# Two-layer network of feed-forward blocks and an attention, LRU and S5 mixer

A Trainium2 kernel in Tile, and a series of changes to it. Each change is traced through the code, then its result is given.

Each layer runs an FFN, a mixer with attention, LRU and S5 branches, and a second FFN over 640 tokens. Weight slabs arrive by DMA, are split into a high and a low part by ScalarE and VectorE, and each product with them is three matmuls into a one-bank `mm` tile. In `ffn` the generator `plain` makes 22 hidden tile pairs, which the down projection consumes in the phases that `PHASES` lists, with partial sums kept in a `big` tile or sent to DRAM through `put`. Preparation of the S5 tables and of part of the modulation columns runs as background steps, called by `plain` at numbered slots, two per hidden tile pair. Tiles come from pools with a fixed number of slots per tag, and data dependencies and slot releases order the engines.

## The inputs

The reference program's inputs, by name, type and shape:

~~~text
x_prompt: float32 [1, 128, 1024]
x_sample: float32 [1, 512, 1024]
c: float32 [1, 1024]
cache_k: float32 [1, 2, 128, 2, 64]
cache_v: float32 [1, 2, 128, 2, 64]
state_lru: float32 [1, 2, 2, 512]
state_ssm: float32 [1, 2, 2, 2, 32, 64]
c_ctx: float32 [1024]
w_mod: float32 [2, 1024, 9216]
b_mod: float32 [2, 9216]
g_pre: float32 [2, 3, 1024]
g_post: float32 [2, 3, 1024]
w_ffn_gate: float32 [2, 2, 1024, 2816]
w_ffn_up: float32 [2, 2, 1024, 2816]
w_ffn_down: float32 [2, 2, 2816, 1024]
w_in: float32 [2, 1024, 5376]
w_conv: float32 [2, 4, 512]
b_conv: float32 [2, 512]
w_lru_a: float32 [2, 2, 8, 64, 64]
b_lru_a: float32 [2, 2, 512]
w_lru_x: float32 [2, 2, 8, 64, 64]
b_lru_x: float32 [2, 2, 512]
lru_lambda: float32 [2, 2, 512]
s5_lambda_re: float32 [2, 2, 32, 64]
s5_lambda_im: float32 [2, 2, 32, 64]
s5_log_step: float32 [2, 2, 32]
s5_b_re: float32 [2, 2, 32, 64, 16]
s5_b_im: float32 [2, 2, 32, 64, 16]
s5_c_re: float32 [2, 2, 32, 16, 64]
s5_c_im: float32 [2, 2, 32, 16, 64]
s5_d: float32 [2, 512]
w_glu: float32 [2, 512, 2048]
attn_sink: float32 [2, 8]
w_o_lru: float32 [2, 512, 1024]
w_o_attn: float32 [2, 512, 1024]
w_out: float32 [2, 1024, 1024]
~~~

## The kernel

This version passes the check below. Parts that the changes do not touch are left out, as marked.

~~~python
import math
from contextlib import ExitStack
import numpy as np
import concourse.bass as bass
import concourse.tile as tile
from concourse import mybir
F32 = mybir.dt.float32
F32R = mybir.dt.float32r
BF16 = mybir.dt.bfloat16
AF = mybir.ActivationFunctionType
ALU = mybir.AluOpType
AX = mybir.AxisListType
P = 128
D = 1024
KC = 8
L = 2
T = 640
NT = 5
FF = 2816
NJ = 22
PHASES = {(0, 0): (6, 8, 8), (0, 1): (6, 8, 8), (1, 0): (11, 11), (1, 1): (11, 11)}
PAIRED = ()
TH = 320
TA = 384
TB = 256
EPS = 1e-6
class Builder:
    def __init__(self, ctx, tc, A, O, dbg=None, stop=None):
        self.tc, self.nc, self.A, self.O = tc, tc.nc, A, O
        self.dbg, self.stop = dbg, stop
        pool = lambda name, bufs, space=None: ctx.enter_context(
            tc.tile_pool(name=name, bufs=bufs, space=space) if space else tc.tile_pool(name=name, bufs=bufs))
        self.cp = pool("cp", 1)
        self.pp = pool("pp", 22)
        self.wp = pool("wp", 7)
        self.big = pool("big", 1)
        self.xp = pool("xp", 2)
        self.rawp = pool("rawp", 2)
        self.hlp = pool("hlp", 6)
        self.tmp = pool("tmp", 3)
        self.bg = pool("bg", 2)
        self.sm = pool("sm", 4)
# ... lines 43 to 45 left out
    def nm(self, s):
        self.uid += 1
        return f"{s}_{self.uid}"
    def P_(self, dt=F32, shape=None):
        return self.pp.tile(shape or [P, T], dt, tag="P", name=self.nm("P"))
    def W_(self):
        return self.wp.tile([P, 2560], F32, tag="W", name=self.nm("W"))
    def S_(self, n=1, dt=F32):
        return self.sm.tile([P, n], dt, tag=f"s{n}", name=self.nm("s"))
    def mm(self):
        return self.psm.tile([P, 512], F32, tag="mm", name=self.nm("mm"))
    def tr(self):
        return self.mm()
    def slab(self, src, after=()):
        nc = self.nc
        raw = self.rawp.tile([P, 1024], F32, tag="raw", name=self.nm("raw"))
        self.last_slab = nc.sync.dma_start(raw, src)
        out = []
        with ExitStack() as st:
            for x in after:
                st.enter_context(self.tc.issue_after(x.ins))
            for i in range(2):
                out.append(self.parts(raw[:, i * 512:(i + 1) * 512]))
        return out
    def parts(self, src):
        if self.spare:
            hi, lo = self.spare.pop(0)
        else:
            hi = self.hlp.tile([P, 512], F32R, tag="whi", name=self.nm("whi"))
            lo = self.hlp.tile([P, 512], F32R, tag="wlo", name=self.nm("wlo"))
        self.split(hi, lo, src)
        return hi, lo
    def mm3(self, ps, whi, wlo, ahi, alo, first, last):
        nc = self.nc
        nc.tensor.matmul(ps, whi, ahi, start=first, stop=False)
        nc.tensor.matmul(ps, whi, alo, start=False, stop=False)
        nc.tensor.matmul(ps, wlo, ahi, start=False, stop=last)
    def split(self, hi, lo, src, scale=None):
        nc = self.nc
        if scale is None:
            nc.scalar.copy(hi, src)
            return nc.vector.tensor_tensor(lo, src, hi.bitcast(F32), ALU.subtract)
        else:
            nc.scalar.mul(hi, src, scale)
            nc.vector.scalar_tensor_tensor(out=lo, in0=src, scalar=scale, in1=hi.bitcast(F32),
                                           op0=ALU.mult, op1=ALU.subtract)
    def silu_rows(self):
        nc = self.nc
        w = self.cp.tile([P, 2, 1024], F32, name="srows")
        for ci, name in enumerate(("c_ctx", "c")):
            for h in range(2):
# ... lines 97 to 99 left out
                t = self.tmp.tile([P, 512], F32, tag="tmp", name=self.nm("tmp"))
# ... lines 101 to 104 left out
    def mod_init(self):
        nc = self.nc
        self.mod = {}
        for l in range(L):
            b = self.cp.tile([P, 72], F32, name=f"bmod{l}")
            nc.sync.dma_start(b, self.A["b_mod"][l])
            gp = self.cp.tile([P, 24], F32, name=f"gpre{l}")
            nc.sync.dma_start(gp, self.A["g_pre"][l])
            gq = self.cp.tile([P, 24], F32, name=f"gpost{l}")
            nc.sync.dma_start(gq, self.A["g_post"][l])
            m = self.cp.tile([P, 2, 72], F32, name=f"mod{l}")
            self.mod[l] = dict(b=b, gpre=gp, gpost=gq, mm=m, m=[m[:, c] for c in range(2)])
    def first_norm(self):
# ... lines 118 to 121 left out
        xs = [self.xp.tile([P, 1024], F32, tag="x", name=self.nm("x")) for _ in range(2)] + \
            [self.bg.tile([P, 1024], F32, tag="bg", name=self.nm("x")) for _ in range(2)] + \
# ... lines 124 to 126 left out
        def load_x(t):
            nc.sync.dma_start(xs[t], A["x_all"][t])
        def load_mod():
            i = len(mods)
            if i % 4 < 2:
                w = self.W_()[:, :2048]
            elif i % 4 == 2:
                self.wbig = self.big.tile([P, 5120], F32, tag="big", name=self.nm("wmod"))
                w = self.wbig[:, :2048]
            else:
                w = self.wbig[:, 2048:4096]
            nc.sync.dma_start(w, A["w_mod0"][i])
            mods.append(w.rearrange("p (k c) -> p k c", k=KC))
        def load_slab():
            i = len(slabs)
            slabs.append(self.slab(A["w_up" if i == 1 else "w_gate"][0, 0, i // 2]))
# ... lines 143 to 145 left out
        sc = self.sm.tile([P, 2, 8, 2], F32, tag="sc", name="sc", bufs=1)
# ... lines 147 to 151 left out
        scb = self.tmp.tile([P, 8, 2, 16], F32, tag="tmp", name="scb")
        v.tensor_copy(scb, sc[:, 1].unsqueeze(3).to_broadcast([P, 8, 2, 16]))
        def take(t):
            x = xs[t]
            ss = self.S_()
            nc.scalar.activation(junk, x, AF.Square, scale=1.0 / 32.0, accum_out=ss)
            v.tensor_scalar(x, x, self.rstd(ss), None, ALU.mult)
            for q in range(2):
                ps = self.tr()
                for i in range(4):
                    nc.tensor.transpose(ps[:, i * P:(i + 1) * P], x[:, (4 * q + i) * P:(4 * q + i + 1) * P], self.ident)
                for i in range(4):
                    (nc.scalar.copy if i % 2 else v.tensor_copy)(xT[4 * q + i][:, t * P:(t + 1) * P], ps[:, i * P:(i + 1) * P])
        def block(kb):
# ... lines 166 to 171 left out
            r = self.tmp.tile([P, 512], F32, tag="tmp", name=self.nm("r"))
# ... lines 173 to 189 left out
            else:
                v.tensor_tensor(lo, xT[kb], hi.bitcast(F32), ALU.subtract)
        def product(kb):
            for (y, (c0, n)), ps in acc.items():
                whi, wlo = slabs[y][kb // 4]
                cs = slice(kb % 4 * P, kb % 4 * P + P)
                self.mm3(ps[:, :n], whi[:, cs], wlo[:, cs], hT[kb][0][:, c0:c0 + n], hT[kb][1][:, c0:c0 + n],
                         kb == 0, kb == KC - 1)
# ... lines 198 to 208 left out
    FP = (2, 4, 6)
    ORDER = "x3 s x4 c w s w s w w w w w w".split()
    def mod_tile(self, l, col, rows):
        nc = self.nc
        w = self.bg.tile([P, 1024], F32, tag="bg", name=self.nm("wmod"))
        nc.sync.dma_start(w, self.A["w_mod"][l, col])
        m = self.mod[l]["mm"][:, :, col]
        for c in range(2):
            jk = self.tmp.tile([P, 1024], BF16, tag="tmp", name=self.nm("junk"))
            nc.vector.scalar_tensor_tensor(out=jk, in0=w, scalar=1.0, in1=rows[:, c], op0=ALU.mult, op1=ALU.mult,
                                           accum_out=m[:, c:c + 1])
        nc.vector.tensor_tensor(m, m, self.mod[l]["b"][:, col:col + 1].to_broadcast([P, 2]), ALU.add)
    def rows(self, pg, f, pn):
        nc, v = self.nc, self.nc.vector
        s = self.tmp.tile([P, 512], F32, tag="tmp", name=self.nm("rows"))[:, :16]
# ... lines 224 to 228 left out
        if pn:
            l, ph = pn
            a = self.sm.tile([P, 2, 8], F32, tag="acol", name=self.nm("acol"), bufs=2)
# ... lines 232 to 238 left out
        g = self.tmp.tile([32, P], F32, tag="tmp", name=self.nm("grow"))
        nc.scalar.copy(g[:16], ps[:16, :P])
        d = self.dr.tile([2, 1024], F32, tag=self.nm("gd"), name=self.nm("gd"))
# ... lines 242 to 249 left out
    def rstd(self, ss, ss2=None):
        nc = self.nc
        ms = self.S_()
        if ss2 is None:
            nc.vector.tensor_scalar(ms, ss, EPS, None, ALU.add)
        else:
            nc.vector.tensor_scalar(ms, ss, ss2, EPS, ALU.add, ALU.add)
        rs = self.S_()
        self.last_n = nc.gpsimd.tensor_tensor(rs, ms, self.mhalf, ALU.pow)
        return rs
    def prenorm(self, t, x, R, hT):
        nc, v = self.nc, self.nc.vector
        n = self.bg.tile([P, 1024], F32, tag="bg", name=self.nm("n"))
# ... lines 263 to 266 left out
        def turn():
            self.turn(t, n, R, hT)
# ... lines 269 to 297 left out
    PIECES = {0: [(0, 128, 0, 0)], 1: [(0, 128, 0, 128)], 2: [(0, 64, 0, 256), (64, 64, 1, 0)],
              3: [(0, 128, 1, 64)], 4: [(0, 128, 1, 192)]}
    def combine(self, hT, hs, half, cs):
        nc, v, g = self.nc, self.nc.vector, self.nc.gpsimd
        T = {k: (z[:, 0, :, cs], z[:, 1, :, cs]) for k, z in hT.t.items()}
# ... lines 303 to 307 left out
        tl = lambda: self.tmp.tile([P, 512], F32, tag="tmp", name=self.nm("tc"))[:, :4 * n].rearrange("p (k t) -> p k t", k=4)
# ... lines 309 to 320 left out
        return self.split(*T["T4"], t1)
    def flush(self):
        late, self.late = self.late, []
        for f in late:
            f()
    def new_hT(self, paired=False):
        class H(list):
            pass
        if paired:
            h = H()
            h.t = {k: self.wp.tile([P, 2, 4, TH], F32R, tag="W", name=self.nm("h" + k))
                   for k in ("B11", "B21", "T1", "T3", "T2", "B22", "T4")}
        else:
            q = [[self.wp.tile([P, 4, T], F32R, tag="W", name=self.nm("h")) for _ in range(2)] for _ in range(2)]
# ... lines 335 to 338 left out
    def load_x(self, t, src):
        x = self.xp.tile([P, 1024], F32, tag="x", name=self.nm("x"))
        with self.tc.issue_after(self.last_slab.ins):
            self.nc.sync.dma_start(x, src)
        return x
    def post_half(self, t, nh, ps, part, R, add):
        nc, v = self.nc, self.nc.vector
        p = part[t][nh]
        g = R["G"][0 if t == 0 else 1][nh]
        ss = self.sm.tile([P, 1], F32, tag="ss", name=self.nm("ss"), bufs=12)
        if add:
            v.tensor_tensor(p, p, ps, ALU.add)
        f = p if add else ps
        nc.scalar.activation(ps if add else p, f, AF.Square, scale=1.0 / 32.0, accum_out=ss)
        v.tensor_tensor(p, f, g, ALU.mult)
        return ss
# ... lines 355 to 372 left out
    def ffn(self, l, i, hT, ph, nxt, last, first=None):
        nc, A = self.nc, self.A
        phases = PHASES[l, i]
        part = None
        dram = len(phases) > 2
        hidden = self.paired(l, i, hT) if hT.paired else self.plain(l, i, hT, first)
        it = iter(self.down_halves(l, i))
        for ch, n in enumerate(phases):
            hid = [next(hidden) for _ in range(n)]
            final = ch == len(phases) - 1
            if not dram and not final:
                part = self.new_part()
            if final:
                next(hidden, None)
                hTn = None if last else self.new_hT(nxt[1] != 1 and (nxt[0], nxt[1] // 2) in PAIRED)
                sst = [[None, None] for _ in range(NT)]
            for nh in range(2):
                ps = [self.mm() for _ in range(NT)]
                STG = self.stage(self.STG[0], hTn) if (final and nh == 1) else 0
                for jj in range(n - STG):
                    if last and final and nh == 0 and jj == 1:
                        w = self.W_()
                        self.xpre = [self.xp.tile([P, 1024], F32, tag="x", name=self.nm("x")) for _ in range(2)] + \
                            [self.bg.tile([P, 1024], F32, tag="bg", name=self.nm("x")) for _ in range(2)] + [w[:, :1024]]
                        for t in range(NT):
                            nc.sync.dma_start(self.xpre[t], self.xsrc[t])
                    if dram and final and nh == 0 and jj == 0:
                        part = self.new_part()
                        for t in range(NT):
                            nc.gpsimd.dma_start(part[t].whole, self.pd[t])
                    if final and nh == 0 and jj == 3:
                        R = self.rows((l, ph), 0.5, None if last else nxt)
                    whi, wlo = next(it)
                    for t in range(NT):
                        ts = slice(t * P, (t + 1) * P)
                        self.mm3(ps[t], hid[jj][0][:, ts], hid[jj][1][:, ts], whi, wlo, jj == 0, jj == n - 1)
                rest = self.rest(it, STG, hTn if final else None)
                for t in range(NT):
                    ts = slice(t * P, (t + 1) * P)
                    for r, (whi, wlo) in enumerate(rest):
                        jj = n - STG + r
                        self.mm3(ps[t], hid[jj][0][:, ts], hid[jj][1][:, ts], whi, wlo, jj == 0, jj == n - 1)
                    if final:
                        sst[t][nh] = self.post_half(t, nh, ps[t], part, R, True)
                        if nh == 1:
                            self.post(t, part[t], sst[t], R, hTn, last)
                    elif dram:
                        self.put(t, nh, ps[t], ch)
                    else:
                        nc.scalar.copy(part[t][nh], ps[t])
        return None if last else hTn
    def put(self, t, nh, ps, ch):
        nc = self.nc
        k = (5 * nh + t) % 4
        o = (self.xp if k % 2 else self.bg).tile([P, 512], F32, tag="x" if k % 2 else "bg", name=self.nm("put"))
        nc.scalar.copy(o, ps)
        d = self.pd[t][:, nh * 512:nh * 512 + 512]
        if ch:
            nc.gpsimd.dma_start(d, o, accum_op=ALU.add)
        else:
            nc.gpsimd.dma_start(d, o)
    def plain(self, l, i, hT, first):
        nc, A = self.nc, self.A
        ahead = None
        for j in range(NJ):
            self.background(2 * j)
            if j == 0 and first:
                wg, wu, w = first[0]
            else:
                wg = ahead[0] if ahead else self.slab(A["w_gate"][l, i, j])
                wu = self.slab(A["w_up"][l, i, j])
            hh, hl = self.P_(F32R), self.P_(F32R)
            for h in self.HALF:
                c0, n = h
                if j == 0 and first:
                    pg, pu = first[1].pop((0, h)), first[1].pop((1, h))
                    if c0 == 0:
                        ahead = w, first[1].pop((2, h))
                else:
                    if ahead and j:
                        pg, ahead = ahead[1], None
                    else:
                        pg = self.gemm_fm(wg, range(KC), hT, n, c0)
                    pu = self.gemm_fm(wu, range(KC), hT, n, c0)
                    if j == 0 and c0 == 0:
                        self.flush()
                        w = self.slab(A["w_gate"][l, i, 1], self.norm)
                        ahead = w, self.gemm_fm(w, range(KC), hT, n, c0)
                t = self.tmp.tile([P, 512], F32, tag="tmp", name=self.nm("tmp"))[:, :n]
                nc.scalar.activation(t, pg[:, :n], AF.Tanh, scale=0.5)
                nc.vector.scalar_tensor_tensor(out=t, in0=t, scalar=1.0, in1=pg[:, :n], op0=ALU.add, op1=ALU.mult)
                nc.vector.scalar_tensor_tensor(out=t, in0=t, scalar=0.5, in1=pu[:, :n], op0=ALU.mult, op1=ALU.mult)
                self.prod = self.split(hh[:, c0:c0 + n], hl[:, c0:c0 + n], t)
            self.background(2 * j + 1)
            yield hh, hl
    def stage(self, n, hT):
        return n - 1 if hT is not None and hT.paired else n
    def rest(self, it, n, hT=None):
        if n:
            if hT is not None and hT.paired:
                self.spare = [tuple(self.P_(F32R, [P, 512]) for _ in range(2)) for _ in range(n - 6)]
            else:
                w = self.wp.tile([P, 5, 512], F32R, tag="W", name=self.nm("wr"))
                self.spare = [(w[:, 2 * i], w[:, 2 * i + 1]) for i in range(n - 6)]
        return [next(it) for _ in range(n)]
    def down_halves(self, l, i):
        for s in range(NJ):
            for h in self.slab(self.A["w_down"][l, i, s]):
                yield h
    def new_part(self):
        class H(list):
            pass
        b = self.big.tile([P, 5120], F32, tag="big", name=self.nm("part"))
        out = []
        for t in range(NT):
            p = H(b[:, (2 * t + h) * 512:(2 * t + h + 1) * 512] for h in range(2))
            p.whole = b[:, 1024 * t:1024 * t + 1024]
            out.append(p)
        return out
    def background(self, slot):
        for f in self.bgq.pop(slot, ()):
            f()
    def held(self, f):
        with self.tc.issue_after(self.prod.ins), self.tc.issue_after(self.last_slab.ins):
            f()
    def plan(self, s5, mods, first):
        q = {}
        for k, f in s5:
            q.setdefault(k, []).append(f)
        n = len(mods)
        free = [j for j in range(first, NJ)]
        for i, f in enumerate(mods):
            j = free[i * len(free) // n]
            f = lambda f=f: self.held(f)
            q.setdefault(2 * j + 1, []).append(f)
        if not hasattr(self, "srows"):
            q.setdefault(2 * first + 1, []).insert(0, lambda: self.held(self.silu_rows))
        self.bgq = q
    def cmul(self, ore, oim, ar, ai, br, bi, t1, t2, neg_im=False, eng=None):
        v = eng or self.nc.vector
        v.tensor_tensor(t1, ar, br, ALU.mult)
        v.tensor_tensor(t2, ai, bi, ALU.mult)
        v.tensor_tensor(ore, t1, t2, ALU.subtract)
        v.tensor_tensor(t1, ar, bi, ALU.mult)
        v.tensor_tensor(t2, ai, br, ALU.mult)
        if neg_im:
            v.scalar_tensor_tensor(out=oim, in0=t1, scalar=-1.0, in1=t2, op0=ALU.mult, op1=ALU.subtract)
        else:
            v.tensor_tensor(oim, t1, t2, ALU.add)
    def s5_prep(self, l):
# ... lines 523 to 525 left out
        rec = self.cp.tile([P, 3, 32], F32, name=f"rec{l}")
        self.rec[l] = rec
        B = {}
        def alloc():
            big = self.big.tile([P, 5120], F32, tag="big", name=self.nm("s5p"))
# ... lines 531 to 619 left out
        def b2():
# ... lines 621 to 627 left out
            dd = self.tmp.tile([P, 8], F32, tag="tmp", name=self.nm("dd"))
            nc.sync.dma_start(dd, A["s5_d"][l])
            for q in range(4):
# ... lines 631 to 634 left out
                nc.gpsimd.dma_start(self.kd[l].rearrange("g c (j d) -> c g j d", d=16)[:, 8 * q:8 * q + 8, 7], k0[r])
        def asm():
            kt = self.ktd[l].rearrange("i (g d c) x -> d (i g) c x", g=4, d=2)
            nc.sync.dma_start(self.kd[l][:, :, 128:240], kt[0][:, :, 0:112])
            nc.sync.dma_start(self.kd[l][:, :, 0:112], kt[1][:, :, 16:128])
        mv = lambda m, ri: m[:, :, ri].rearrange("p g (s c) -> p g s c", c=16)
        def build(i):
# ... lines 642 to 649 left out
            self.cmul(mv(m1, 0), mv(m1, 1), bc[0], bc[1], tb[0], tb[1], B["t3"], B["t4"], eng=nc.gpsimd)
            self.cmul(mv(m2, 0), mv(m2, 1), cc[0], cc[1], ta[0], ta[1], B["t1"], B["t2"], True)
            v.tensor_copy(bz[0:64, :, :, 0], bb[0:64, :, g4])
            v.tensor_copy(bz[64:128, :, :, 1], bb[64:128, :, g4])
        def finish(i):
            g4 = slice(4 * i, 4 * i + 4)
            bz, m2, kt = B["bz"], B["m2"], B["kt"][i % 2]
            m1 = B["m1"][i % 2]
            nc.sync.dma_start(self.m2d[l][i], m2.rearrange("p g r m -> p (g r m)"))
            ps = self.tr()
            for ri in range(2):
                for g in range(4):
                    nc.tensor.matmul(ps[32 * g:32 * g + 32, :P], bz[:, ri, g].rearrange("p d c -> p (d c)"), m2[:, g, ri],
                                     start=ri == 0, stop=ri == 1)
            nc.scalar.copy(kt, ps[:, :P])
            nc.gpsimd.dma_start(self.ktd[l][i], kt)
            mf = m1.rearrange("p g r m -> p (g r m)")
            for h in range(2):
                ps = self.tr()
                for k in range(4):
                    g, ri = 2 * h + k // 2, k % 2
                    nc.tensor.transpose(ps[:, k * P:(k + 1) * P], m1[:, g, ri], self.ident)
                nc.scalar.copy(mf[:, h * 512:(h + 1) * 512], ps)
            nc.gpsimd.dma_start(self.m1d[l][i], mf)
        def toep():
            for r in range(8):
                nc.sync.dma_start(self.m3d[l][r * 16:(r + 1) * 16],
                                  self.kd[l][:, :, r * 16:r * 16 + P].rearrange("g c x -> c g x"))
        bd = [lambda i=i: build(i) for i in range(8)]
        fn = [lambda i=i: finish(i) for i in range(8)]
        def a_():
            with self.tc.issue_after(self.turned.ins) if self.turned else ExitStack():
                a()
        s = self.SLOTS[l]
        return [(s[0], a_), (s[1], b1), (s[2], bd[0])] + \
            [x for i in range(7) for x in ((s[3 + i], fn[i]), (s[3 + i] + 1, bd[i + 1]))] + \
            [(s[10], fn[7]), (s[11], b2), (s[11] + 2, asm), (s[11] + 4, toep)]
    SLOTS = ((1, 3, 4, 6, 9, 12, 15, 18, 21, 24, 27, 27), (1, 3, 4, 6, 9, 12, 15, 18, 21, 24, 27, 27))
    def gemm_fm(self, w, kcs, act, n, c0):
        ps = self.mm()
        for x, kc in enumerate(kcs):
            whi, wlo = w[x // 4]
            cs = slice((x % 4) * P, (x % 4 + 1) * P)
            self.mm3(ps[:, :n], whi[:, cs], wlo[:, cs], act[kc][0][:, c0:c0 + n], act[kc][1][:, c0:c0 + n],
                     x == 0, x == len(kcs) - 1)
        return ps
    HALF = ((0, TA), (TA, TB))
    STG = (8, 7)
    def mixer(self, l, hT):
        nc, A, v = self.nc, self.A, self.nc.vector
        H = []
# ... lines 701 to 704 left out
        for _ in side:
            pass
        del qk, side
        scan = self.s5_scan(l, *H)
        lo_out = []
# ... lines 710 to 724 left out
        part = self.new_part()
        hTn = self.new_hT((l, 1) in PAIRED)
        sst = [[None, None] for _ in range(NT)]
        it = (h for s in range(8) for h in self.slab(A["w_out"][l, s]))
        for nh in range(2):
            ps = [self.mm() for _ in range(NT)]
            STG = self.STG[1] if nh else 0
            for kc in range(KC - STG):
                if nh == 0 and kc == 2:
                    R = self.rows((l, 1), 1.0, (l, 2))
# ... lines 735 to 748 left out
    def s5_front(self, l, hT, H):
        nc = self.nc
        ws = [self.slab(self.A["w_in_fm"][l, 0])]
        for m in range(4):
            ut = self.bg.tile([P, 8, 80], F32, tag="bg", name=self.nm("ut"))
            w = ws.pop()
            for c0, n in self.HALF:
                ps = self.gemm_fm(w, range(KC), hT, n, c0)
                o = ut.rearrange("p r k -> p k r")[:, c0 // 8:(c0 + n) // 8, ::-1]
                nc.scalar.copy(o, ps[:, :n].rearrange("p (k s) -> p k s", s=8))
                if c0 == 0 and m < 3:
                    ws.append(self.slab(self.A["w_in_fm"][l, m + 1]))
                if c0:
                    nc.gpsimd.dma_start(self.ud[m * P:(m + 1) * P, :], ut.rearrange("p r k -> p (r k)"))
                yield
        U = self.load_u()
        h, states = self.s5_states(l, U)
        H.extend(h)
        for _ in range(self.US):
            yield
        yield from states
    def load_u(self):
        U = self.W_().rearrange("p (g k) -> p g k", k=80)
        uv = self.ud.rearrange("(g c) (r k) -> r c g k", c=16, r=8)
        for r in range(8):
            self.nc.sync.dma_start(U[r * 16:(r + 1) * 16], uv[r])
        return U
    def dump(self, name, hl):
        if self.dbg_on(name):
            for i, (h, lo) in enumerate(hl):
                t = self.P_()
                self.nc.vector.tensor_tensor(t, h.bitcast(F32), lo.bitcast(F32), ALU.add)
                self.nc.gpsimd.dma_start(self.O["dbg_" + name][i * P:(i + 1) * P, :], t)
    def merge(self, l, hT, br, wname, act, acc, side=()):
        nc, A, v = self.nc, self.A, self.nc.vector
        stt = lambda o, a, s, b, o0, o1: v.scalar_tensor_tensor(out=o, in0=a, scalar=s, in1=b, op0=o0, op1=o1)
        glu = br == 1
        out = []
        wo = None
        for j in range(8):
            for x in side:
                next(x, None)
            wg = self.slab(A["w_in_fm"][l, 12 + 8 * br + j])
            if glu or j % 2 == 0:
                wo = self.slab(A[wname][l, j if glu else j // 2])
            if glu:
                hl = (self.P_(F32R), self.P_(F32R))
                out.append(hl)
            for f in self.mixq.pop((br, j), ()):
                f()
            for c0, n in self.HALF:
                cs = slice(c0, c0 + n)
                pg = self.gemm_fm(wg, range(KC), hT, n, c0)
                tg = self.tmp.tile([P, 512], F32, tag="tmp", name=self.nm("tmp"))[:, :n]
                nc.scalar.activation(tg, pg[:, :n], AF.Tanh, scale=0.5)
                if not glu:
                    po = self.gemm_fm(wo[j % 2:j % 2 + 1], range(4), act, n, c0)
                    if br == 2:
                        stt(acc[j][:, cs], tg, 1.0, po[:, :n], ALU.add, ALU.mult)
                    else:
                        stt(tg, tg, 1.0, po[:, :n], ALU.add, ALU.mult)
                        v.tensor_tensor(acc[j][:, cs], acc[j][:, cs], tg, ALU.add)
                else:
                    pz = self.gemm_fm(wo[:1], range(4), act, n, c0)
                    pb = self.gemm_fm(wo[1:], range(4), act, n, c0)
                    tz = self.tmp.tile([P, 512], F32, tag="tmp", name=self.nm("tmp"))[:, :n]
                    nc.scalar.activation(tz, pb[:, :n], AF.Tanh, scale=0.5)
                    stt(tz, tz, 1.0, pz[:, :n], ALU.add, ALU.mult)
                    stt(tz, tg, 1.0, tz, ALU.add, ALU.mult)
                    stt(tz, tz, 0.5, acc[j][:, cs], ALU.mult, ALU.add)
                    self.split(hl[0][:, cs], hl[1][:, cs], tz, 0.5)
        return out
    def gelu2(self, x, n):
        nc, v = self.nc, self.nc.vector
        t = self.tmp.tile([P, 512], F32, tag="tmp", name=self.nm("tmp"))[:, :n]
        nc.scalar.activation(t, x, AF.Square, scale=math.sqrt(0.044715))
        v.scalar_tensor_tensor(out=t, in0=t, scalar=1.0, in1=x, op0=ALU.add, op1=ALU.mult)
        nc.scalar.activation(t, t, AF.Tanh, scale=math.sqrt(2.0 / math.pi))
        v.scalar_tensor_tensor(out=t, in0=t, scalar=1.0, in1=x, op0=ALU.add, op1=ALU.mult)
        return t
    def lru(self, l, hT, out):
        nc, A, v = self.nc, self.A, self.nc.vector
        lp = self.sm.tile([P, 52], F32, tag="lp", name=self.nm("lp"), bufs=1)
        nc.gpsimd.dma_start(lp, A["lru_prm"][l])
        lv = lp[:, 20:52].rearrange("p (d k m) -> p d k m", d=2, k=4)
        s = self.sm.tile([P, 8, 8], F32, tag="lrus", name=self.nm("lrus"), bufs=1)
        z = lv[:, :, 2]
        sv = lambda i: s[:, i].rearrange("p (d m) -> p d m", d=2)
        e, s1, s2, acc, sp4, nsp4, w0 = (sv(i) for i in range(7))
        v.scalar_tensor_tensor(out=e, in0=z, scalar=-1.0, in1=z, op0=ALU.mult, op1=ALU.min)
# ... lines 839 to 850 left out
        hb = self.sm.tile([P, 2, 2, 4], F32, tag="hb", name=self.nm("hb"), bufs=1)
# ... lines 852 to 855 left out
        def conv(m):
# ... lines 857 to 862 left out
            xc = self.bg.tile([P, 1024], F32, tag="bg", name=self.nm("xc"))[:, :T]
# ... lines 864 to 876 left out
            xs = [self.xp.tile([P, 1024], F32R, tag="x", name=self.nm("xs"))[:, :T], self.P_(F32R)]
            self.split(*xs, xc)
            wls[m] = (whi, wlo), xs, xc
        def scan(m):
# ... lines 881 to 910 left out
            sts[m] = y
        def gate(m):
            y = sts.pop(m)
            w = self.slab(A["w_in_fm"][l, 8 + m])
            hl = (self.P_(F32R), self.P_(F32R))
            out.append(hl)
            for c0, n in self.HALF:
                ps = self.gemm_fm(w, range(KC), hT, n, c0)
                t = self.gelu2(ps[:, :n], n)
                v.scalar_tensor_tensor(out=t, in0=t, scalar=0.5, in1=y[:, c0:c0 + n], op0=ALU.mult, op1=ALU.mult)
                self.split(hl[0][:, c0:c0 + n], hl[1][:, c0:c0 + n], t)
# ... lines 922 to 929 left out
    def s5_states(self, l, U):
        nc, A, v = self.nc, self.A, self.nc.vector
        H = self.big.tile([P, 5120], F32, tag="big", name=self.nm("H")).rearrange("p (r g k) -> p r g k", r=2, g=32)
        fin = self.sm.tile([P, 2, 32], F32, tag="fin", name=self.nm("fin"), bufs=1)
        ini = self.sm.tile([P, 2, 32], F32, tag="ini", name=self.nm("ini"), bufs=1)
        nc.gpsimd.dma_start(ini, A["s5_init"][l])
        def gen():
            for i in range(8):
                m1 = self.bg.tile([P, 4, 2, P], F32, tag="bg", name=self.nm("m1"))
# ... lines 939 to 955 left out
    def s5_scan(self, l, H, fin):
        v = self.nc.gpsimd
        rec = self.rec[l]
        t = self.sm.tile([P, 2, 2, 2, 32], F32, tag="s5t", name=self.nm("s5t"), bufs=1)
# ... lines 960 to 978 left out
    def s5_out(self, l, H, out):
        nc, A, v = self.nc, self.A, self.nc.vector
        H, fin = H
        U = self.load_u()
        yv = self.yd.rearrange("(g c) (s k) -> s c g k", c=16, s=8)
        def load(i):
            m2 = self.bg.tile([P, 4, 2, P], F32, tag="bg", name=self.nm("m2"))
            nc.sync.dma_start(m2.rearrange("p g r m -> p (g r m)"), self.m2d[l][i])
            m3 = self.P_(shape=[P, 4, P])
            nc.sync.dma_start(m3, self.m3d[l][:, 4 * i:4 * i + 4])
            return m2, m3
# ... lines 990 to 1015 left out
        ft = self.tmp.tile([64, P], F32, tag="tmp", name=self.nm("ft"))
# ... lines 1017 to 1034 left out
    def qkv(self, l, hT, side):
# ... lines 1036 to 1042 left out
        kh, kl = (self.wp.tile([P, 2, 1280], F32R, tag="W", name=self.nm("kT")) for _ in range(2))
        V = self.P_().rearrange("p (t x) -> p t x", t=NT)
# ... lines 1045 to 1049 left out
        def rope(dst, ps, t, nh):
# ... lines 1051 to 1057 left out
            tp = self.tmp.tile([P, 512], F32, tag="tmp", name=self.nm("tmp"))[:, :nh * 64]
# ... lines 1059 to 1128 left out
    QS = (0, 1, 2)
    US = 9
    AS = 1
    def attention(self, l, qk, out, side):
        nc, A, v = self.nc, self.A, self.nc.vector
        q, kh, kl, V, cv = qk
        sink = self.sm.tile([P, 2, 8], F32, tag="sink", name=self.nm("sink"), bufs=1)
# ... lines 1136 to 1142 left out
        def scores(pr, t):
            m4 = self.sm.tile([P, 6, 2], F32, tag="m4", name=self.nm("m4"), bufs=4)
# ... lines 1145 to 1169 left out
        def turn(t, pts):
            n = plan[t][1]
            pT = []
            for g in range(2):
                ps = self.tr()
                for b in range(n // P):
                    nc.tensor.transpose(ps[:, b * P:(b + 1) * P], pts[g][:, b * P:(b + 1) * P], self.ident)
                pT.append(self.P_(shape=[P, 512]))
                nc.scalar.copy(pT[g][:, :n], ps[:, :n])
            return pT
        def values(pr, t, pT):
            c0, n, vb, mk = plan[t]
            po = self.mm()
            for b in range(n // P):
                for g in range(2):
                    vv = cv if vb[b] == "c" else V[:, vb[b]]
                    nc.tensor.matmul(po[64 * g:64 * g + 64, :P], vv[:, 64 * g:64 * g + 64],
                                     pT[g][:, b * P:(b + 1) * P], start=b == 0, stop=b == n // P - 1)
            if t == 0:
                out.append((self.P_(F32R), self.P_(F32R)))
            ts = slice(t * P, (t + 1) * P)
            self.split(out[pr][0][:, ts], out[pr][1][:, ts], po[:, :P])
        items = [(pr, t) for pr in range(4) for t in range(NT)]
        LAG = 3
# ... lines 1194 to 1205 left out
    def dbg_on(self, k):
        return "dbg_" + k in self.O
    def lru_out(self):
        ps = self.tr()
        self.nc.tensor.transpose(ps[:16, :P], self.lfin.rearrange("p l d m -> p (l d m)"), self.ident)
        lf = self.tmp.tile([16, P], F32, tag="tmp", name="lf")
        self.nc.scalar.copy(lf, ps[:16, :P])
        self.nc.gpsimd.dma_start(self.O["new_lru"].rearrange("l d (m p) -> (l d m) p", p=P), lf)
    def run(self):
        nc = self.nc
        self.bgq, self.late, self.last_n, self.turned, self.spare = {}, [], None, None, []
        self.ident = self.cp.tile([P, P], F32, name="ident")
        self.mhalf = self.cp.tile([P, 1], F32, name="mhalf")
        nc.vector.memset(self.mhalf, -0.5)
        self.econ = self.cp.tile([P, 1], F32, name="econ")
        nc.vector.memset(self.econ, math.e)
        self.hpi = self.cp.tile([P, 1], F32, name="hpi")
        nc.vector.memset(self.hpi, math.pi / 2)
        self.lfin = self.cp.tile([P, L, 2, 4], F32, name="lfin")
        self.rec = {}
        dr = lambda n, s: self.dr.tile(s, F32, tag=n, name=n)
# ... lines 1227 to 1235 left out
        with self.tc.manual_schedule(engines={nc.sync.engine}):
            hT, first = self.first_norm()
            idb = self.cp.tile([P, P], BF16, name="identb")
            nc.vector.tensor_copy(idb, self.ident)
            self.identb = idb
            mf = self.bg.tile([P, 2, P], F32, tag="bg", name="maskf")
            nc.sync.dma_start(mf, self.A["mask"])
            self.mask = self.cp.tile([P, 2, P], BF16, name="mask")
            nc.vector.tensor_copy(self.mask, mf)
        for l in range(L):
            modq = lambda ll, cols: [lambda c=c: self.mod_tile(ll, c, self.srows) for c in cols]
            self.plan(self.s5_prep(0) if l == 0 else [], modq(l, range(16, 40)), 0 if l else 3)
            self.mixq = {}
            for x, f in enumerate(modq(l, range(40, 64))):
                self.mixq.setdefault((0, x // 2) if x < 16 else (1, x - 16), []).append(f)
            hT = self.ffn(l, 0, hT, 0, (l, 1), self.stop == "ffn0", first if l == 0 else None)
            if self.stop == "ffn0":
                return
            hT = self.mixer(l, hT)
            if self.stop == "mix":
                return
            if l + 1 < L:
                self.plan(self.s5_prep(l + 1), modq(l, range(64, 72)) + modq(l + 1, range(16)), 9)
            else:
                self.plan([(7, self.lru_out)], modq(l, range(64, 72)), 0)
            hT = self.ffn(l, 1, hT, 2, (l + 1, 0), l == L - 1)
HEADS = [0, 4, 1, 5, 2, 6, 3, 7]
def _layout(inp):
    g = {k: np.asarray(v) for k, v in inp.items()}
    c = np.ascontiguousarray
    a = {}
    a["x_all"] = c(np.concatenate([g["x_prompt"].reshape(1, P, D), g["x_sample"].reshape(4, P, D)], 0))
    a["c"] = c(g["c"].reshape(1, D))
    a["c_ctx"] = c(g["c_ctx"].reshape(1, D))
    a["w_mod"] = c(g["w_mod"].reshape(L, D, 72, P).transpose(0, 2, 3, 1))
    a["w_mod0"] = c(g["w_mod"][0, :, :2048].reshape(KC, P, 2, KC, P)
                    .transpose(3, 1, 0, 2, 4).reshape(KC, P, 2048))
    a["ccT"] = c(np.stack([g["c_ctx"].reshape(KC, P).T, g["c"].reshape(KC, P).T], 2))
    a["b_mod"] = c(g["b_mod"].reshape(L, 72, P).transpose(0, 2, 1))
    a["g_pre"] = c(g["g_pre"].reshape(L, 24, P).transpose(0, 2, 1))
    a["g_post"] = c(g["g_post"].reshape(L, 24, P).transpose(0, 2, 1))
    for k, n in (("w_gate", "w_ffn_gate"), ("w_up", "w_ffn_up")):
        a[k] = c(g[n].reshape(L, 2, KC, P, NJ, P).transpose(0, 1, 4, 3, 2, 5).reshape(L, 2, NJ, P, 1024))
    w = g["w_ffn_down"].reshape(L, 2, NJ, P, 2, 512)
    a["w_down"] = np.empty((L, 2, NJ, P, 1024), np.float32)
    for (l, i), phases in PHASES.items():
        order = [(j, nh) for x, n in enumerate(phases) for nh in range(2)
                 for j in range(sum(phases[:x]), sum(phases[:x]) + n)]
        halves = np.stack([w[l, i, j, :, nh] for j, nh in order])
        a["w_down"][l, i] = halves.reshape(NJ, 2, P, 512).transpose(0, 2, 1, 3).reshape(NJ, P, 1024)
    w_in = g["w_in"]
    cols = np.concatenate([w_in[:, :, 1792:2304], w_in[:, :, 768:1792], w_in[:, :, 2304:]], 2)
    a["w_in_fm"] = c(cols.reshape(L, KC, P, 36, P).transpose(0, 3, 2, 1, 4).reshape(L, 36, P, 1024))
    wq = w_in[:, :, :512].reshape(L, D, 8, 64)[:, :, HEADS].reshape(L, 4, 2, P, 512).transpose(0, 1, 3, 2, 4)
    wkv = w_in[:, :, 512:768].reshape(L, 2, 4, P, 256).transpose(0, 1, 3, 2, 4)
    a["w_qkv"] = c(np.concatenate([wq.reshape(L, 4, P, 1024), wkv.reshape(L, 2, P, 1024)], 1))
    a["w_glu"] = c(g["w_glu"].reshape(L, 4, P, 2, 8, P).transpose(0, 4, 2, 3, 1, 5).reshape(L, 8, P, 1024))
    o_sl = lambda w: c(w.reshape(L, 4, P, 4, 2, P).transpose(0, 3, 2, 4, 1, 5).reshape(L, 4, P, 1024))
    a["w_ol"] = o_sl(g["w_o_lru"])
    a["w_oa"] = o_sl(g["w_o_attn"].reshape(L, 8, 64, D)[:, HEADS].reshape(L, 512, D))
    a["w_out"] = c(g["w_out"].reshape(L, 4, 2, P, 2, 512).transpose(0, 4, 1, 3, 2, 5).reshape(L, 8, P, 1024))
    fm = lambda x: x.reshape(L, -1, 4, P).transpose(0, 3, 1, 2)
    dirs = np.stack([g["b_lru_a"], g["b_lru_x"], g["lru_lambda"], g["state_lru"][0]], 2)
    a["lru_prm"] = c(np.concatenate([fm(g["w_conv"]).reshape(L, P, 16), fm(g["b_conv"]).reshape(L, P, 4),
                                     fm(dirs).reshape(L, P, 32)], 2))
    wl = np.stack([g["w_lru_a"], g["w_lru_x"]], 2).reshape(L, 2, 2, 4, 2, 64, 64)
    a["w_lru"] = c(wl.transpose(0, 3, 4, 5, 1, 2, 6).reshape(L, 4, 2, 64, 256))
    rows = lambda x: x.transpose(0, 1, 3, 2).reshape(L, P, 32)
    a["s5_prm"] = c(np.stack([rows(g["s5_lambda_re"]), rows(g["s5_lambda_im"]),
                              rows(np.repeat(g["s5_log_step"][..., None], 64, -1))], 2))
    b = np.stack([g["s5_b_re"], g["s5_b_im"]], 1)
    a["s5_b"] = c(b.transpose(0, 1, 2, 4, 3, 5).reshape(L, 2, P, 32, 16))
    cc = np.stack([g["s5_c_re"], g["s5_c_im"]], 1)
    a["s5_c"] = c(cc.transpose(0, 2, 5, 1, 3, 4).reshape(L, P, 1024))
    d = np.zeros((L, 4, 32, 8), np.float32)
    d[:, :, :16] = g["s5_d"].reshape(L, 4, 8, 16).transpose(0, 1, 3, 2)
    a["s5_d"] = d.reshape(L, P, 8)
    a["s5_init"] = c(g["state_ssm"][0].transpose(0, 1, 4, 2, 3).reshape(L, P, 2, 32))
    ck = g["cache_k"][0].transpose(0, 3, 2, 1)
    a["cache_kT"] = c(np.concatenate([ck, ck], 1))
    a["cache_v"] = c(g["cache_v"][0].reshape(L, P, P))
    a["attn_sink"] = c(g["attn_sink"][:, HEADS])
    pos = np.arange(512)
    inv = (1.0 / (np.float32(10000.0) ** (np.arange(16, dtype=np.float32) / np.float32(16)))).astype(np.float32)
    ang = np.stack([(pos // 64).astype(np.float32)[:, None] * inv, (pos % 64).astype(np.float32)[:, None] * inv], 1)
    co, si = np.cos(ang), np.sin(ang)
    lay = lambda x: c(x.reshape(4, P, 64).transpose(1, 0, 2).astype(np.float32))
    a["rope_cos"] = lay(np.stack([co, co], 2))
    a["rope_sin"] = lay(np.stack([-si, si], 2))
# ... lines 1325 to 1330 left out
OUTS = {"y_prompt": (128, 1024), "y_sample": (512, 1024), "new_k": (L, 128, 128), "new_v": (L, 128, 128),
        "new_lru": (L, 2, 512), "new_ssm": (L, 2, 2, 32, 64)}
def kernel(**inputs):
# ... lines 1334 to 1337 left out
    A = {k: nc.dram_tensor(k, v.shape, mybir.dt.from_np(v.dtype), kind="ExternalInput").ap() for k, v in arrays.items()}
    O = {k: nc.dram_tensor(k, s, F32, kind="ExternalOutput").ap() for k, s in OUTS.items()}
# ... lines 1340 to 1347 left out
~~~

## The check

Each version is built for the chip and then run in the instruction-level simulator with its race detector on. The run must end, and the outputs must be finite and agree with the reference within bounds. A version can fail by a data race (a PSUM bank conflict among them), a semaphore race, a deadlock, NaN or inf, wrong values, a read of memory that it has not written, or a refusal by the build. The simulator fills memory that was never written with NaN and refuses most reads of bytes that still belong to an earlier tile. Tile gives a tile its slot at its first write; tiles of one tag take their slots in the order in which the code first writes them, while other ready work may be reordered; a deadlock over slots is found when the kernel is built.

## Change 1, to the kernel above

This one passes the check and is taken as given; a later change starts from it.

~~~diff
--- before.py
+++ after.py
@@ -465,6 +465,95 @@
                 self.prod = self.split(hh[:, c0:c0 + n], hl[:, c0:c0 + n], t)
             self.background(2 * j + 1)
             yield hh, hl
+    def paired(self, l, i, hT):
+        nc, A, v = self.nc, self.A, self.nc.vector
+        big = self.big.tile([P, 5120], F32, tag="big", name=self.nm("raw2"))
+        sets = [[big[:, o:o + 1024], big[:, o + 1024:o + 2048], big[:, o + 2048:o + 2560]] for o in (0, 2560)]
+        N = NJ // 2
+        todo = [(jp, m) for jp in range(N) for m in range(2)]
+        k = [0]
+        def opened(jp, m, extra=False):
+            if extra:
+                st = [self.rawp.tile([P, 1024], F32, tag="raw", name=self.nm("raw")) for _ in range(2)] + \
+                    [self.P_(shape=[P, 512])]
+            else:
+                st = sets[k[0] % 2]
+                k[0] += 1
+            g = self.seven(A["w_pair"][l - 1, i, m, jp], st, hT.t, [self.P_(), self.P_()])
+            return g, next(g)
+        ahead = {}
+        for jp in range(N):
+            hid = [(self.P_(F32R), self.P_(F32R)) for _ in range(2)]
+            for m in range(2):
+                self.background(4 * jp + 2 * m)
+                if jp == 0 and m == 0:
+                    for x in range(2):
+                        ahead[0, x] = opened(0, x)
+                    self.flush()
+                    with ExitStack() as es:
+                        for x in self.norm:
+                            es.enter_context(self.tc.issue_after(x.ins))
+                        ahead[1, 0] = opened(1, 0, True)
+                g, out = ahead.pop((jp, m), None) or opened(jp, m)
+                for done in g:
+                    for f, h in done:
+                        z = out[f][:, h * TH:(h + 1) * TH]
+                        if m == 0:
+                            t = self.tmp.tile([P, 512], F32, tag="tmp", name=self.nm("tmp"))[:, :TH]
+                            nc.scalar.activation(t, z, AF.Tanh, scale=-0.5 if f else 0.5)
+                            v.scalar_tensor_tensor(out=z, in0=t, scalar=1.0, in1=z, op0=ALU.add, op1=ALU.mult)
+                        else:
+                            y = gate[f][:, h * TH:(h + 1) * TH]
+                            v.scalar_tensor_tensor(out=z, in0=z, scalar=0.5, in1=y, op0=ALU.mult, op1=ALU.mult)
+                            self.prod = self.split(*(x[:, h * TH:(h + 1) * TH] for x in hid[f]), z)
+                if m == 0:
+                    gate = out
+                self.background(4 * jp + 2 * m + 1)
+            del g, out
+            yield hid[0]
+            yield hid[1]
+    def seven(self, src, st, T, out):
+        nc, v, g = self.nc, self.nc.vector, self.nc.gpsimd
+        x, y, s = st
+        nc.sync.dma_start(x, src[:, :1024])
+        self.last_slab = nc.sync.dma_start(y, src[:, 1024:])
+        a11, a12, a21, a22 = x[:, :512], x[:, 512:], y[:, :512], y[:, 512:]
+        add = lambda o, a, b: g.tensor_tensor(o, a, b, ALU.add)
+        o = [[z[:, h * TH:(h + 1) * TH] for h in range(2)] for z in out]
+        def product(ps, a, b, more=False):
+            whi, wlo = self.parts(a)
+            for k in range(4):
+                cs = slice(k * P, (k + 1) * P)
+                for e, (w, z) in enumerate(((whi, 0), (whi, 1), (wlo, 0))):
+                    nc.tensor.matmul(ps[:, :TH], w[:, cs], T[b][:, z, k], start=not more and k == e == 0,
+                                     stop=k == 3 and e == 2, skip_group_check=more)
+        add(s, a21, a22)
+        add(a21, a21, a11)
+        pa, pb = self.mm(), self.mm()
+        product(pa, a11, "B11")
+        nc.scalar.copy(o[0][0], pa[:, :TH])
+        add(a11, s, a11)
+        product(pb, a12, "B21")
+        v.tensor_tensor(o[0][0], o[0][0], pb[:, :TH], ALU.add)
+        add(a12, a11, a12)
+        yield out
+        yield [(0, 0)]
+        pe, pf = self.mm(), self.mm()
+        product(pe, s, "T1")
+        nc.scalar.copy(o[1][1], pe[:, :TH])
+        product(pf, a21, "T3")
+        v.tensor_tensor(o[1][1], o[1][1], pf[:, :TH], ALU.add)
+        product(pa, a11, "T2", True)
+        nc.scalar.copy(o[0][1], pa[:, :TH])
+        nc.scalar.copy(o[1][0], pa[:, :TH])
+        v.tensor_tensor(o[1][1], o[1][1], pa[:, :TH], ALU.add)
+        yield [(1, 1)]
+        product(pe, a12, "B22", True)
+        v.tensor_tensor(o[0][1], o[0][1], pe[:, :TH], ALU.add)
+        yield [(0, 1)]
+        product(pf, a22, "T4", True)
+        v.tensor_tensor(o[1][0], o[1][0], pf[:, :TH], ALU.add)
+        yield [(1, 0)]
     def stage(self, n, hT):
         return n - 1 if hT is not None and hT.paired else n
     def rest(self, it, n, hT=None):
~~~

## Change 2, to the kernel above

~~~diff
--- before.py
+++ after.py
@@ -18,7 +18,7 @@
 NT = 5
 FF = 2816
 NJ = 22
-PHASES = {(0, 0): (6, 8, 8), (0, 1): (6, 8, 8), (1, 0): (11, 11), (1, 1): (11, 11)}
+PHASES = {(l, i): (11, 11) for l in range(2) for i in range(2)}
 PAIRED = ()
 TH = 320
 TA = 384
@@ -684,7 +684,7 @@
         return [(s[0], a_), (s[1], b1), (s[2], bd[0])] + \
             [x for i in range(7) for x in ((s[3 + i], fn[i]), (s[3 + i] + 1, bd[i + 1]))] + \
             [(s[10], fn[7]), (s[11], b2), (s[11] + 2, asm), (s[11] + 4, toep)]
-    SLOTS = ((1, 3, 4, 6, 9, 12, 15, 18, 21, 24, 27, 27), (1, 3, 4, 6, 9, 12, 15, 18, 21, 24, 27, 27))
+    SLOTS = ((1, 3, 4, 8, 12, 16, 20, 24, 28, 32, 36, 36), (1, 3, 5, 8, 12, 16, 20, 24, 28, 32, 36, 36))
     def gemm_fm(self, w, kcs, act, n, c0):
         ps = self.mm()
         for x, kc in enumerate(kcs):
~~~

The change gives every FFN call the two phases (11, 11) and spreads the S5 preparation over later background slots, up to slot 40. Two things are to be checked: whether the last access to the `s5p` tile of `big` comes before the first write of the `part` tile from `new_part`, and whether the 22 `hid` tiles of a phase fit in `pp` beside its other live tiles.

`PHASES[0, 0]` has two entries, so `dram` is false and `ffn` calls `new_part` after eleven `next(hidden)`, when `plain` has run slots 0 to 21. The tile's first write is `nc.scalar.copy(part[t][nh], ps[t])`. The one `big` slot is held by `s5p`, the working store of `build` and `finish`. `SLOTS[0]` puts `finish(4)` at 24 and `finish(7)` at 36, behind that copy.

So `part` waits for `s5p`, and `s5p` waits for `finish(4)`, whose `ps = self.tr()` is an `mm` tile. Such a tile fills a 2 KiB bank, and the PSUM page of the Trainium skill gives eight banks. The stalled copies keep the five `ps` of `nh == 0`. The `nh == 1` tiles come next and take the three remaining banks; the fourth finds none, and the tile of `finish(4)` stands behind it. The circle is closed.

In `pp`, eleven pairs are 22 `hid` tiles for 22 slots, and `plain` takes nothing else there. `ffn(0, 1)` repeats the `big` fault but is built later.

Verdict: it deadlocks.

Result: the version deadlocked.

~~~text
DeadlockException: Deadlock detected!
Tile sink_3406_21887 (needed by I-21888, InstDMACopy from kernel.py::1136) is waiting for a slot of tag 'sink' of pool 'sm' (bufs=1); all of that tag's slots are held by sink_892_5976.
Tile ini_3468_22234 (needed by I-22235, InstDMACopy from kernel.py::935) is waiting for a slot of tag 'ini' of pool 'sm' (bufs=1); all of that tag's slots are held by ini_954_6323.
Tile lp_3657_23124 (needed by I-23125, InstDMACopy from kernel.py::832) is waiting for a slot of tag 'lp' of pool 'sm' (bufs=1); all of that tag's slots are held by lp_1143_7213.
Tile part_331_2315 (needed by I-2546, InstTensorCopy from kernel.py::422) is waiting for a slot of tag 'big' of pool 'big' (bufs=1); all of that tag's slots are held by s5p_105_666.
[cut]
~~~

## Change 3, on top of change 1

This one passes the check and is taken as given; a later change starts from it.

~~~diff
--- before.py
+++ after.py
@@ -18,8 +18,8 @@
 NT = 5
 FF = 2816
 NJ = 22
-PHASES = {(0, 0): (6, 8, 8), (0, 1): (6, 8, 8), (1, 0): (11, 11), (1, 1): (11, 11)}
-PAIRED = ()
+PHASES = {(0, 0): (11, 11), (0, 1): (8, 6, 8), (1, 0): (6, 8, 8), (1, 1): (6, 8, 8)}
+PAIRED = ((1, 0), (1, 1))
 TH = 320
 TA = 384
 TB = 256
@@ -772,8 +772,8 @@
         s = self.SLOTS[l]
         return [(s[0], a_), (s[1], b1), (s[2], bd[0])] + \
             [x for i in range(7) for x in ((s[3 + i], fn[i]), (s[3 + i] + 1, bd[i + 1]))] + \
-            [(s[10], fn[7]), (s[11], b2), (s[11] + 2, asm), (s[11] + 4, toep)]
-    SLOTS = ((1, 3, 4, 6, 9, 12, 15, 18, 21, 24, 27, 27), (1, 3, 4, 6, 9, 12, 15, 18, 21, 24, 27, 27))
+            [(s[10], fn[7]), (21, b2), (23, asm), (25, toep)]
+    SLOTS = ((1, 3, 4, 7, 9, 11, 13, 15, 17, 19, 21), (1, 3, 5, 6, 8, 10, 12, 14, 16, 18, 20))
     def gemm_fm(self, w, kcs, act, n, c0):
         ps = self.mm()
         for x, kc in enumerate(kcs):
@@ -883,8 +883,6 @@
             if glu:
                 hl = (self.P_(F32R), self.P_(F32R))
                 out.append(hl)
-            for f in self.mixq.pop((br, j), ()):
-                f()
             for c0, n in self.HALF:
                 cs = slice(c0, c0 + n)
                 pg = self.gemm_fm(wg, range(KC), hT, n, c0)
@@ -1333,10 +1331,7 @@
             nc.vector.tensor_copy(self.mask, mf)
         for l in range(L):
             modq = lambda ll, cols: [lambda c=c: self.mod_tile(ll, c, self.srows) for c in cols]
-            self.plan(self.s5_prep(0) if l == 0 else [], modq(l, range(16, 40)), 0 if l else 3)
-            self.mixq = {}
-            for x, f in enumerate(modq(l, range(40, 64))):
-                self.mixq.setdefault((0, x // 2) if x < 16 else (1, x - 16), []).append(f)
+            self.plan(self.s5_prep(0) if l == 0 else [], modq(l, range(16, 64)), 0 if l else 3)
             hT = self.ffn(l, 0, hT, 0, (l, 1), self.stop == "ffn0", first if l == 0 else None)
             if self.stop == "ffn0":
                 return
@@ -1365,6 +1360,10 @@
     a["g_post"] = c(g["g_post"].reshape(L, 24, P).transpose(0, 2, 1))
     for k, n in (("w_gate", "w_ffn_gate"), ("w_up", "w_ffn_up")):
         a[k] = c(g[n].reshape(L, 2, KC, P, NJ, P).transpose(0, 1, 4, 3, 2, 5).reshape(L, 2, NJ, P, 1024))
+        a[k] = a[k][:L - 1]
+    w = np.stack([g["w_ffn_gate"], g["w_ffn_up"]], 2)[1:]
+    a["w_pair"] = c(w.reshape(L - 1, 2, 2, 2, 4, P, NJ // 2, 2, P).transpose(0, 1, 2, 6, 5, 7, 3, 4, 8)
+                    .reshape(L - 1, 2, 2, NJ // 2, P, 2048))
     w = g["w_ffn_down"].reshape(L, 2, NJ, P, 2, 512)
     a["w_down"] = np.empty((L, 2, NJ, P, 1024), np.float32)
     for (l, i), phases in PHASES.items():
~~~

## Change 4, on top of change 3

~~~diff
--- before.py
+++ after.py
@@ -772,8 +772,8 @@
         s = self.SLOTS[l]
         return [(s[0], a_), (s[1], b1), (s[2], bd[0])] + \
             [x for i in range(7) for x in ((s[3 + i], fn[i]), (s[3 + i] + 1, bd[i + 1]))] + \
-            [(s[10], fn[7]), (21, b2), (23, asm), (25, toep)]
-    SLOTS = ((1, 3, 4, 7, 9, 11, 13, 15, 17, 19, 21), (1, 3, 5, 6, 8, 10, 12, 14, 16, 18, 20))
+            [(s[10], fn[7]), (s[11], b2), (s[11] + 2, asm), (s[11] + 4, toep)]
+    SLOTS = ((1, 3, 4, 6, 9, 12, 15, 18, 21, 24, 27, 27), (1, 3, 4, 6, 9, 12, 15, 18, 21, 24, 27, 27))
     def gemm_fm(self, w, kcs, act, n, c0):
         ps = self.mm()
         for x, kc in enumerate(kcs):
~~~

The change restores the twelve-entry `SLOTS` tuples, so that S5 preparation again runs through slot 31, while `PHASES` and `PAIRED` stay as they are. Two things are to be checked: whether every `build` and `finish` that uses the `s5p` tile of `big` precedes the first write of `part` in each FFN call, and whether `b2`, `asm` and `toep` follow the last `finish` in slot order.

In the version it starts from, `PHASES[0, 0]` is `(11, 11)`, so `ffn(0, 0)` calls `new_part` when `plain` has run slots 0 to 21. The tile's first write is `nc.scalar.copy(part[t][nh], ps[t])`. The restored `SLOTS[0]` puts `finish(5)` at 21, but `build(6)` at 22, `finish(6)` at 24, `build(7)` at 25 and `finish(7)` at 27. These last four use `s5p`, which holds the one `big` slot, and stand behind the copy.

`part` waits for `s5p`, and `s5p` for `finish(6)`, which needs an `mm` tile from `self.tr()`. Each `mm` tile fills one of PSUM's eight banks. The waiting copies hold the five of `nh == 0`, the `nh == 1` products take the other three, and their last two tiles find none. The tile of `finish(6)` is behind those two in the tag, so `s5p` is never released.

`b2` shares slot 27 and stands behind `finish(7)` in the list; `asm` is at 29 and `toep` at 31, so that order holds.

Verdict: it deadlocks.

Result: the version deadlocked.

~~~text
DeadlockException: Deadlock detected!
Tile sink_3686_22527 (needed by I-22528, InstDMACopy from kernel.py::1223) is waiting for a slot of tag 'sink' of pool 'sm' (bufs=1); all of that tag's slots are held by sink_964_6144.
Tile ini_3748_22874 (needed by I-22875, InstDMACopy from kernel.py::1022) is waiting for a slot of tag 'ini' of pool 'sm' (bufs=1); all of that tag's slots are held by ini_1026_6491.
Tile lp_3937_23764 (needed by I-23765, InstDMACopy from kernel.py::919) is waiting for a slot of tag 'lp' of pool 'sm' (bufs=1); all of that tag's slots are held by lp_1215_7381.
Tile part_367_2449 (needed by I-2680, InstTensorCopy from kernel.py::422) is waiting for a slot of tag 'big' of pool 'big' (bufs=1); all of that tag's slots are held by s5p_105_666.
[cut]
~~~

## Change 5, to the kernel above

~~~diff
--- before.py
+++ after.py
@@ -684,7 +684,7 @@
         return [(s[0], a_), (s[1], b1), (s[2], bd[0])] + \
             [x for i in range(7) for x in ((s[3 + i], fn[i]), (s[3 + i] + 1, bd[i + 1]))] + \
             [(s[10], fn[7]), (s[11], b2), (s[11] + 2, asm), (s[11] + 4, toep)]
-    SLOTS = ((1, 3, 4, 6, 9, 12, 15, 18, 21, 24, 27, 27), (1, 3, 4, 6, 9, 12, 15, 18, 21, 24, 27, 27))
+    SLOTS = ((1, 3, 4, 8, 12, 16, 20, 24, 28, 32, 36, 36), (1, 3, 5, 8, 12, 16, 20, 24, 28, 32, 36, 36))
     def gemm_fm(self, w, kcs, act, n, c0):
         ps = self.mm()
         for x, kc in enumerate(kcs):
~~~

The change moves most S5 preparation steps to later background slots, four apart, with `toep` at slot 40, and leaves `PHASES` alone. Two things are to be checked: whether `plain` reaches every slot in `SLOTS` before the mixer reads `m1d`, `m2d` and `m3d`, and whether the `s5p` tile of `big` is last accessed before `new_part`'s tile is first written.

`plain` calls `self.background(2 * j)` and `self.background(2 * j + 1)` for j from 0 to 21, so slots 0 to 43 all run. In both tuples `finish(7)` and then `b2` fall on slot 36, `asm` on 38 and `toep` on 40. The phases `(6, 8, 8)` sum to 22, so `ffn` draws every tile before its last products, and `run` calls `mixer` after `ffn`. The writes of `m1d` and `m2d` in `finish` and of `m3d` in `toep` precede the mixer's loads, which wait for them.

Three phases make `dram` true: the first two send their sums through `put` to `pd` and take no `big` tile. `new_part` is called under `if dram and final and nh == 0 and jj == 0:`, behind all 44 slots. `finish(7)` and `b2` are at 36, and `asm` and `toep` name only `ktd`, `kd` and `m3d`, so `s5p` is released without needing anything later. Layer 1 keeps `(11, 11)`, but `run` plans no `s5_prep` in its calls.

Verdict: it passes the check.

Result: the version passed the check.

## Change 6, to the kernel above

~~~diff
--- before.py
+++ after.py
@@ -683,8 +683,8 @@
         s = self.SLOTS[l]
         return [(s[0], a_), (s[1], b1), (s[2], bd[0])] + \
             [x for i in range(7) for x in ((s[3 + i], fn[i]), (s[3 + i] + 1, bd[i + 1]))] + \
-            [(s[10], fn[7]), (s[11], b2), (s[11] + 2, asm), (s[11] + 4, toep)]
-    SLOTS = ((1, 3, 4, 6, 9, 12, 15, 18, 21, 24, 27, 27), (1, 3, 4, 6, 9, 12, 15, 18, 21, 24, 27, 27))
+            [(s[10], fn[7]), (21, b2), (23, asm), (25, toep)]
+    SLOTS = ((1, 3, 4, 7, 9, 11, 13, 15, 17, 19, 21), (1, 3, 5, 6, 8, 10, 12, 14, 16, 18, 20))
     def gemm_fm(self, w, kcs, act, n, c0):
         ps = self.mm()
         for x, kc in enumerate(kcs):
~~~

The change packs the S5 preparation steps two slots apart, fixes `b2`, `asm` and `toep` at slots 21, 23 and 25, and shortens each `SLOTS` tuple to eleven entries. Two things are to be checked: whether each `build` and `finish` still runs in its required order with `b2` after the last `finish`, and whether the denser steps obtain their `mm` and `tmp` slots among the FFN's own tiles.

Each tuple has eleven entries, and `s[10]` is the last index used. Layer 0 runs `build(0)` at 4, `finish(0)` at 7 and `build(1)` at 8, then by twos to `build(7)` at 20 and `finish(7)` at 21; layer 1 goes from `build(0)` at 5 and `finish(0)` at 6 to `finish(7)` at 20. Each `build(i + 1)` follows `finish(i)`, so `m2` and `bz` are read before they are rewritten. At slot 21 the list has `finish(7)` ahead of `b2`. `b2` fills `kd` columns 112 to 127 and `asm`, at 23, the rest of 0 to 239, which is all that `toep` reads at 25.

`finish` empties each `mm` tile by `nc.scalar.copy` into `kt` or `mf`, views that exist already, and takes no `tmp` tile; `b2` shows one, `dd`. `background` is never called inside the `HALF` loop, where `pg`, `pu` and `t` are consumed, and `ahead` is used up at j = 1, before slot 4. Neither `build` nor `finish` holds an `mm` or `tmp` slot while waiting for a later tile.

Verdict: it passes the check.

Result: the version passed the check.
